# A change to a kernel

A Trainium2 kernel in raw Bass. Each change is traced through the code before it is run; then its result is given, and at the end why.

## The inputs

From the reference program:

~~~python
D_MODEL = 1024
BATCH = 1
SEQ = 256
DEPTH = 1
HEAD_DIM = 64
MOBA_HEADS = 8
MOBA_BLOCK = 256
MOBA_TOPK = 3
MOBA_Q_CHUNK = 16
SWA_Q_HEADS = 8
SWA_KV_HEADS = 2
SWA_WINDOW = 128
MEM_LEN = 256
XATTN_HEADS = 4
XATTN_HEAD_DIM = 128
N_GROUPS = 4
EXPERTS_PER_GROUP = 8
EXPERT_TOPK = 2
D_EXPERT = 256
RMS_EPS = 1e-6
NEG = -1e30
MOBA_WIDTH = MOBA_HEADS * HEAD_DIM
SWA_Q_WIDTH = SWA_Q_HEADS * HEAD_DIM
SWA_KV_WIDTH = SWA_KV_HEADS * HEAD_DIM
IN_SPLITS = (MOBA_WIDTH, MOBA_WIDTH, MOBA_WIDTH,
             SWA_Q_WIDTH, SWA_KV_WIDTH, SWA_KV_WIDTH,
             D_MODEL, D_MODEL)
IN_WIDTH = sum(IN_SPLITS)
kernel_name = "hybrid_moba_swa_gated_hiermoe"
_drawn_inputs = setup_inputs
def setup_inputs(seed: int = 0) -> dict:
    key = jax.random.key(seed)
    ks = jax.random.split(key, 24)
    L, D = DEPTH, D_MODEL
    f32 = jnp.float32
    nrm = lambda k, shape, fan_in: jax.random.normal(k, shape, f32) * (fan_in ** -0.5)
    gain = lambda k, shape: 1.0 + 0.02 * jax.random.normal(k, shape, f32)
    return {
        "x": jax.random.normal(ks[0], (BATCH, SEQ, D), f32),
        "mem": jax.random.normal(ks[1], (BATCH, MEM_LEN, D), f32),
        "mix_norm_g": gain(ks[2], (L, D)),
        "w_in": nrm(ks[3], (L, D, IN_WIDTH), D),
        "moba_out_w": nrm(ks[4], (L, MOBA_WIDTH, D), MOBA_WIDTH),
        "swa_out_w": nrm(ks[5], (L, SWA_Q_WIDTH, D), SWA_Q_WIDTH),
        "swa_sinks": 0.5 * jax.random.normal(ks[6], (L, SWA_Q_HEADS), f32),
        "mix_out_w": nrm(ks[7], (L, D, D), D),
        "xattn_norm_g": gain(ks[8], (L, D)),
        "mem_norm_g": gain(ks[9], (L, D)),
        "xattn_wq": nrm(ks[10], (L, D, XATTN_HEADS * XATTN_HEAD_DIM), D),
        "xattn_wkv": nrm(ks[11], (L, D, 2 * XATTN_HEADS * XATTN_HEAD_DIM), D),
        "xattn_wo": nrm(ks[12], (L, XATTN_HEADS * XATTN_HEAD_DIM, D), XATTN_HEADS * XATTN_HEAD_DIM),
        "ffn_norm_g": gain(ks[13], (L, D)),
        "router_group_w": nrm(ks[14], (L, D, N_GROUPS), D),
        "router_group_b": 0.01 * jax.random.normal(ks[15], (L, N_GROUPS), f32),
        "router_expert_w": nrm(ks[16], (L, D, N_GROUPS * EXPERTS_PER_GROUP), D),
        "router_expert_b": 0.01 * jax.random.normal(ks[17], (L, N_GROUPS * EXPERTS_PER_GROUP), f32),
        "expert_w_gate": nrm(ks[18], (L, N_GROUPS, EXPERTS_PER_GROUP, D, D_EXPERT), D),
        "expert_w_up": nrm(ks[19], (L, N_GROUPS, EXPERTS_PER_GROUP, D, D_EXPERT), D),
        "expert_w_down": nrm(ks[20], (L, N_GROUPS, EXPERTS_PER_GROUP, D_EXPERT, D), D_EXPERT),
        "final_norm_g": gain(ks[21], (D,)),
    }
def setup_inputs(seed=0):
    import zlib
    import numpy as np
    out = dict(_drawn_inputs(seed))
    spreads = {}
    factors = {'xattn_norm_g': 8.0,
     'mem_norm_g': 8.0,
     'router_group_b': 200.0,
     'router_expert_b': 42.488,
     'final_norm_g': 20.814,
     'ffn_norm_g': 8.0}
    for name, (base, spread) in spreads.items():
        noise = np.random.default_rng([zlib.crc32(name.encode()), seed]).standard_normal(out[name].shape)
        drawn = base * np.exp(spread * noise) if base else spread * noise
        out[name] = __import__('jax').numpy.asarray(drawn.astype(out[name].dtype))
    for name, factor in factors.items():
        out[name] = (out[name] * factor).astype(out[name].dtype)
    return out
~~~

## The kernel

This version passes the check below. Parts that the changes do not touch are left out, as marked.

~~~python
from contextlib import ExitStack
import concourse.bass as bass
from concourse import mybir
P = 128
class HalvesByK:
    def __init__(self, first, second, each):
        self.parts, self.each = (first, second), each
    def __getitem__(self, index):
        part, k = divmod(index[1], self.each)
        return self.parts[part][(index[0], k, *index[2:])]
def hybrid_layer(nc, x, mem, mix_norm_g, w_in, moba_out_w, swa_out_w, swa_sinks, mix_out_w, xattn_norm_g,
                 mem_norm_g, xattn_wq, xattn_wkv, xattn_wo, ffn_norm_g, router_group_w, router_group_b,
# ... lines 13 to 17 left out
    T, D = x.shape[1], x.shape[2]
    TT, KD = T // P, D // P
    HD, HEADS, WINDOW = 64, 8, 128
    PAIRS = HEADS // 2
    XH = 4
# ... lines 23 to 25 left out
    NG, EPG = expert_w_gate.shape[1], expert_w_gate.shape[2]
    NE, FE = NG * EPG, expert_w_gate.shape[4]
    KF = FE // P
    WIN = 32
    QE = P // WIN
# ... lines 31 to 34 left out
    CW = 256
    HK = 4
# ... lines 37 to 71 left out
    NC, NH = len(kinds), len(halves)
    at = {k: kinds.index(k) for k in kinds}
# ... lines 74 to 78 left out
    def evac_count(c):
        if kinds[c] in ON_DVE:
            return sum(ON_DVE.get(k, 0) for k in kinds[:c + 1])
        held = 1 if at["vx"] <= c < last["vx"] else 0
        return sum(k not in ON_DVE for k in kinds[:c + 1]) - held - (1 if c >= last["vx"] else 0)
    NW, NS = 3, 3
# ... lines 85 to 104 left out
    with ctx:
# ... lines 106 to 110 left out
        def sb(name, shape, dt, offset=None):
            n = 4
            for s in shape[1:]:
                n *= s
            offset = region((n + 31) // 32 * 32) if offset is None else offset
            return nc.alloc_sbuf_tensor_at(name, shape, dt, offset=offset)
# ... lines 117 to 141 left out
        g_first = sb("g_first", [KD, P], F32, sc_at + 512)
        xprob = sb("xprob", [P, XH, TT, T], F32, sc_at)
        w_at = region(NW * HK * CW * 4)
        w_raw = sb("w_raw", [P, NW, HK, CW], F32, w_at)
        spare_at = region(4096)
        ring_at = [region(8192) for _ in range(NS)]
        w_hi = [sb(f"w_hi{b}", [P, HK, CW], F32R, a) for b, a in enumerate(ring_at)]
        w_lo = [sb(f"w_lo{b}", [P, HK, CW], F32R, a + 4096) for b, a in enumerate(ring_at)]
# ... lines 150 to 152 left out
        h2T_hi = sb("h2T_hi", [P, KD, T], F32R, mix_at)
        h2T_lo = sb("h2T_lo", [P, KD, T], F32R, mix_at + 8192)
        oxT_hi = sb("oxT_hi", [P, XH, T], F32R, mix_at)
        oxT_lo = sb("oxT_lo", [P, XH, T], F32R, mix_at + 8192)
        xpT = sb("xpT", [P, 2, 2 * T], F32, mix_at + 4096)
        h3T = [sb(f"h3T{u}", [P, 2, T], F32, mix_at + (4096, 6144, 12288, 14336)[u]) for u in range(4)]
        xres_at = region(8192)
        xres = sb("xres", [P, TT, D], F32, xres_at)
        slot_at += [mem_at, r3, r3 + 8192, r1, r1 + 8192, r2, r2 + 8192, sc_at, w_at, w_at + 8192, *ring_at,
                    mix_at, mix_at + 8192, xres_at]
        assert len(slot_at) == SLOTS and spare_at == w_at + 12288
        assert all(slot_at[s + 1] == slot_at[s] + 8192 for s in range(SLOTS - 1))
        slot_pairs = [sb(f"moe_pair{s}", [P, 4096], F32, slot_at[2 * s]) for s in range(SLOTS // 2)]
        slots = [slot_pairs[s // 2][:, s % 2 * 2048:(s % 2 + 1) * 2048] for s in range(SLOTS)]
        xn_at = region(8192)
        xn = sb("xn", [P, TT, D], F32, xn_at)
# ... lines 169 to 174 stand in the diff
        y1_sb = sb("y1_sb", [P, 512], F32, own + 2048)
        hid = sb("hid", [P, FE], F32, own + 2048)
        hidT = sb("hidT", [P, KF, P], F32, own + 2048)
        selwT = sb("selwT", [P, T], F32, own + 4096)
        sel = sb("sel", [P, TT, QE, WIN], F32, own + 5120)
        dist = sb("dist", [P, 2, SK], F32, own)
        vx = sb("vx", [P, TT, XH * P], F32, own)
        ones = sb("ones", [P, P], F32, own + 3072)
        below = sb("below", [P, P], F32, own + 3584)
        ones_r = sb("ones_r", [P, P], F32R, own + 4096)
        below_r = sb("below_r", [P, P], F32R, own + 4608)
        wrg = sb("wrg", [P, KD, NG + NE], F32, own + 5120)
# ... lines 187 to 197 left out
                    n *= s
                at += (n + 31) // 32 * 32
                assert at <= end
                return nc.alloc_sbuf_tensor_at(name, shape, dt, offset=at - (n + 31) // 32 * 32)
            return tile
        small = packed(own, own + 2048)
        logit = small("logit", [P, TT, NE])
# ... lines 205 to 215 stand in the diff
        wfirst = small("wfirst", [P, TT, NE])
        cmax, over, nover = small("cmax", [P, 1]), small("over", [P, 8]), small("nover", [P, 1])
        wboth, posm = sb("wboth", [P, TT, NE], F32), sb("posm", [P, TT, NE], F32)
        trips = sb("trips", [P, 1], I32)
        ident = sb("ident", [P, P], F32)
        gains_moe = sb("gains_moe", [P, KH, RUN], F32)
        br_all = sb("br_all", [P, NG + NE], F32)
        iota_e = sb("iota_e", [P, NE], F32)
# ... lines 224 to 227 left out
        br = sb("br", [1, NG + NE], F32, mix_at)
# ... lines 229 to 231 left out
        gains = early("gains", [P, 4, KD])
# ... lines 233 to 239 left out
        PJ, SC, PT, PO = ([ctx.enter_context(nc.psum_tensor(f"{n}{i}", [P, 512], F32)) for i in range(2)]
                          for n in ("proj", "score", "probt", "attno"))
        LOGIT, LISTED, COUNTS = SC[0], SC[1], PT[0]
        ACC = ((PO[0], PJ[1]), (PO[1], PT[1]))
        HID_T, SEL_T = PT[0][:, 0:KF * P], SC[1][:, 0:T]
        LAST_UP = PT[0][:, FE:2 * FE]
        LAST_Y1 = (SC[1][:, 0:CW], PT[0][:, 0:CW])
# ... lines 247 to 253 stand in the diff
        mem_in, first_gain_in, gain_in, small_in, wr_in, fin_in, gm_in = (
            sem(n) for n in ("mem_in", "first_gain_in", "gain_in", "small_in", "wr_in", "fin_in", "gm_in"))
        w_first_in, hi_part, lo_part = (sem(n) for n in ("w_first_in", "hi_part", "lo_part"))
        w_in_sem = [sem(f"w_loaded{i}") for i in range(NW)]
        moe_in = [sem(f"moe_loaded{i}") for i in range(SLOTS)]
        ends_in = [sem(f"first_and_last_loaded{c}") for c in range(MOE_CHUNKS)]
        LAST_LANDED = 48
        last_cols_in = sem("last_columns_loaded")
        c_ident, c_ones, c_misc, c_gain, c_sink = (
            sem(n) for n in ("c_ident", "c_ones", "c_misc", "c_gain", "c_sink"))
        c_gain_ps = sem("c_gain_ps")
        hi_done, lo_done, half_done, ev_act, ev_dve = (
            sem(n) for n in ("hi_done", "lo_done", "half_done", "ev_act", "ev_dve"))
        sq_done, ms_done, rs_done, xn_done, row_ps, row_set = (
            sem(n) for n in ("sq_done", "ms_done", "rs_done", "xn_done", "row_ps", "row_set"))
        nt_ps, nt_hi, nt_lo = (sem(n) for n in ("nt_ps", "nt_hi", "nt_lo"))
        s_ps, s_bias, s_max, s_exp, s_inv, s_norm, pt_ps, pt_sb, pv_ps, mix_hi, mix_lo = (
            sem(n) for n in ("s_ps", "s_bias", "s_max", "s_exp", "s_inv", "s_norm", "pt_ps", "pt_sb", "pv_ps",
                             "mix_hi", "mix_lo"))
        sig_done, mg_part, mg_sum, mg_hi, mg_lo = (
            sem(n) for n in ("sig_done", "mg_part", "mg_sum", "mg_hi", "mg_lo"))
        xscale_set = sem("xscale_set")
        xs_ps, xs_max, xs_exp, xs_inv, xs_norm, xpt_ps, xpt_act, xpt_dve, xpv_ps, ox_hi, ox_lo = (
            sem(n) for n in ("xs_ps", "xs_max", "xs_exp", "xs_inv", "xs_norm", "xpt_ps", "xpt_act", "xpt_dve",
                             "xpv_ps", "ox_hi", "ox_lo"))
        fin_g_ps, fin_g_set, ones_row_set = (sem(n) for n in ("fin_g_ps", "fin_g_set", "ones_row_set"))
        h3_act, h3_dve, r_ew, r_weight, r_posm, r_slots, w_step, logits_ps = (
            sem(n) for n in ("h3_act", "h3_dve", "r_ew", "r_weight", "r_posm", "r_slots", "w_step", "logits_ps"))
        r_step, r_top, r_exp, r_mask, pos_ps, trips_set = (
            sem(n) for n in ("r_step", "r_top", "r_exp", "r_mask", "pos_ps", "trips_set"))
        sel_made, gather_ps, moe_x_sb, selT_ps, selT_sb, chunk_used, silu_done, hid_done = (
            sem(n) for n in ("sel_made", "gather_ps", "moe_x_sb", "selT_ps", "selT_sb", "chunk_used",
                             "silu_done", "hid_done"))
        hidT_ps, hidT_sb, y_act, y_dve, y0_ps = (
# ... lines 288 to 293 stand in the diff
        back_ps = [[sem(f"back_ps{t}{half}") for half in range(2)] for t in range(TT)]
        fin_xg, fin_act, fin_dve, out_done = (sem(n) for n in ("fin_xg", "fin_act", "fin_dve", "out_done"))
        block = ctx.enter_context(nc.Block())
        MEM_NORM, X2_NORM, X3_NORM, FINAL_NORM = 1, 2, 3, 4
        V1 = last["vx"]
        def sq_count(n, t):
            return 2 * n + t + 1 if n in (0, MEM_NORM) else 4 + 4 * (n - X2_NORM) + 3 + t
        STEPS = HEADS + 3
        FIRST_UNDER = 6
        XS_BANKS = (SC[0], SC[1], PO[0], PO[1])
# ... lines 304 to 309 left out
        def _(sp):
            def load_half(g):
                if g >= NW:
                    sp.wait_ge(lo_done, g - NW + 1)
# ... lines 314 to 317 left out
            def load_whole(i, quad):
# ... lines 319 to 324 left out
                sp.dma_start(slots[s][:].unsqueeze(1), src).then_inc(moe_in[s], 16)
            def load_gate_or_up(c, s, e0, arrived):
                kh, j, pair = c // QE, c // 2 % 2, c % 2
                dst = slots[s][:].rearrange("p (e n) -> p e n", e=2)
                for i in range(2):
                    e = e0 + 2 * pair + i
                    sp.dma_start(dst[:, i:i + 1], (wg_v, wu_v)[j][kh, :, e:e + 1, :]).then_inc(arrived, 16)
            def load_down_pair(c, s, e0, arrived):
                kt, pair = divmod(c - GU_CHUNKS, 2)
                dst = slots[s][:].rearrange("p (e d) -> p e d", e=2)
                for i in range(2):
                    e = e0 + 2 * pair + i
                    sp.dma_start(dst[:, i:i + 1], wd_v[kt, :, e:e + 1, :]).then_inc(arrived, 16)
# ... lines 338 to 345 left out
            def load_last(c):
# ... lines 347 to 349 left out
                else:
# ... lines 351 to 353 left out
                    for i in range(parts):
                        col = half * 512 + i * width
                        dst = slots[s][:, i * QE * width:(i + 1) * QE * width].rearrange("p (e d) -> p e d", e=QE)
                        sp.dma_start(dst, wd_v[kt, :, e0:e0 + QE, col:col + width])\
                            .then_inc(last_cols_in if i else ends_in[c], 16)
            for t in range(TT):
                sp.dma_start(xres[:, t], x[0, t * P:(t + 1) * P, :]).then_inc(x_in[t], 16)
# ... lines 361 to 367 left out
            for g in range(NW, NH):
# ... lines 369 to 387 left out
                if g in (2 * last["mix"] + 5, 2 * last["mix"] + 7):
                    sp.wait_ge(half_done, 2 * last["mix"] + 2)
                    load_first(11 + (g - 2 * last["mix"] - 5) // 2)
                if g == 2 * at["vx"] + 5:
                    sp.wait_ge(half_done, 2 * at["vx"] + 2)
                    load_first(13)
            assert prefetched == 8
            sp.wait_ge(half_done, 2 * V1 + 2)
# ... lines 396 to 398 left out
            sp.wait_ge(lo_done, NH - 1)
            load_first(16)
            sp.wait_ge(lo_done, NH)
            load_first(17)
            for b in range(NS):
                sp.wait_ge(half_done, NH - NS + b + 1)
                load_first(18 + b)
            sp.wait_ge(logits_ps, 1)
# ... lines 407 to 409 left out
            sp.wait_ge(res_copied, 1)
# ... lines 411 to 429 left out
        def _(pool):
            pool.memset(ident[:], 0.0).then_inc(c_misc, 1)
# ... lines 432 to 459 left out
            pool.tensor_copy(ones_r[:], ones[:]).then_inc(c_misc, 1)
            pool.tensor_copy(below_r[:], below[:]).then_inc(c_misc, 1)
            def inverse_root(n):
                for t in range(TT):
                    pool.wait_ge(ms_done, 2 * n + t + 1)
                    pool.tensor_tensor(rnorm[:, n, t:t + 1], mean_eps[:, n, t:t + 1], mhalf[:, 0:1], ALU.pow)\
                        .then_inc(rs_done, 1)
# ... lines 467 to 494 left out
            for t in range(TT):
# ... lines 496 to 500 left out
                pool.tensor_tensor(wboth[:, t], wboth[:, t], wfirst[:, t], ALU.add).then_inc(r_weight, 1)
            inverse_root(FINAL_NORM)
        @block.scalar
        def _(act):
            act.dma_start(g_first[:], mix_norm_g[0].rearrange("(k p) -> k p", p=P)).then_inc(first_gain_in, 16)
            for i, g in enumerate((mem_norm_g, xattn_norm_g, ffn_norm_g)):
                act.dma_start(g_rows[i * KD:(i + 1) * KD, :], g[0].rearrange("(k p) -> k p", p=P)).then_inc(gain_in, 16)
# ... lines 508 to 511 left out
            act.dma_start(br[:, 0:NG], router_group_b).then_inc(small_in, 16)
            act.dma_start(br[:, NG:NG + NE], router_expert_b).then_inc(small_in, 16)
# ... lines 514 to 524 left out
            def unit_hi(n, hi, u):
                act.wait_ge(nt_ps, 4 * n + u + 1)
# ... lines 527 to 531 left out
            def split_hi(g):
# ... lines 533 to 535 left out
                if g >= NS:
                    act.wait_ge(half_done, g - NS + 1)
                act.activation(w_hi[g % NS][:], w_raw[:, g % NW], ACT.Copy).then_inc(hi_done, 1)
            def evacuate(c):
                k, i, src = kinds[c], kinds[:c].count(kinds[c]), PJ[c % 2]
                two = src[:].rearrange("p (a n) -> p a n", a=2)
                act.wait_ge(half_done, 2 * c + 2)
# ... lines 543 to 547 left out
            def evacuate_values():
                act.wait_ge(half_done, 2 * last["va"] + 2)
                for t in range(TT):
                    act.wait_ge(rs_done, t + 1)
                    act.activation(va[:, t], VA_BANKS[t][:], ACT.Copy, scale=rnorm[:, 0, t:t + 1]).then_inc(ev_act, 1)
# ... lines 553 to 563 left out
            def prob_out(j):
# ... lines 565 to 567 left out
                for hh in range(2):
                    act.activation(probT[:, hh], PT[hh][:, 0:SK], ACT.Copy).then_inc(pt_sb, 1)
            def mix_out_hi(j):
                act.wait_ge(pv_ps, j + 1)
                act.activation(mixT_hi[:, j], PO[j % 2][:, 0:T], ACT.Copy).then_inc(mix_hi, 1)
# ... lines 573 to 577 left out
            act.activation(w_hi[0][:, 0:2], w_raw[:, 0, 0:2], ACT.Copy).then_inc(hi_part, 1)
            unit_hi(0, hT_hi, 1)
            act.wait_ge(w_in_sem[0], 16)
            act.activation(w_hi[0][:, 2:4], w_raw[:, 0, 2:4], ACT.Copy).then_inc(hi_done, 1)
            act.wait_ge(w_in_sem[1], 16)
            act.activation(w_hi[1][:, 0:2], w_raw[:, 1, 0:2], ACT.Copy).then_inc(hi_part, 1)
            unit_hi(0, hT_hi, 2)
            act.activation(w_hi[1][:, 2:4], w_raw[:, 1, 2:4], ACT.Copy).then_inc(hi_done, 1)
# ... lines 586 to 617 left out
            act.wait_ge(ev_dve, evac_count(last["gate"]))
            sigmoids(0)
            def merged_hi(m):
                act.wait_ge(mg_sum, m + 1)
                act.activation(mgT_hi[:, 2 * m:2 * m + 2], gates[:, 2 * m:2 * m + 2], ACT.Copy).then_inc(mg_hi, 1)
# ... lines 623 to 648 left out
            act.wait_ge(ev_dve, evac_count(last["mix"]))
# ... lines 650 to 666 left out
            act.wait_ge(half_done, 2 * V1 + 2)
            act.activation(vx[:, 0], VX_BANKS[0][:], ACT.Copy).then_inc(ev_act, 1)
            def ox_out_hi(h):
                act.wait_ge(xpv_ps, h + 1)
                act.activation(oxT_hi[:, h], PO[h % 2][:, 0:T], ACT.Copy).then_inc(ox_hi, 1)
            for h in range(XH):
                if h % 2 == 0:
# ... lines 674 to 676 left out
                    act.activation(xpT[:, 0], XT_BANKS[0][:], ACT.Copy).then_inc(xpt_act, 1)
# ... lines 678 to 681 left out
            split_hi(2 * V1 + 5)
            def h3_out(u):
                act.wait_ge(nt_ps, 4 * X3_NORM + u + 1)
                act.activation(h3T[u][:], NT_BANKS3[u][:].rearrange("p (k q) -> p k q", k=2),
                               ACT.Copy).then_inc(h3_act, 1)
            h3_out(0)
            act.wait_ge(ev_dve, evac_count(NC - 1) - 2)
# ... lines 689 to 700 stand in the diff
                    act.activation(dst, src, ACT.Copy, scale=rnorm[:, X3_NORM, t:t + 1]).then_inc(xg_done, 1)
            act.wait_ge(r_top, 2)
            for t in range(TT):
                act.activation(g_exp[:, t], g_log[:, t, 0:NG], ACT.Exp, bias=g_neg[:, t:t + 1],
                               accum_out=g_sum[:, t:t + 1]).then_inc(r_exp, 1)
            for t in range(TT):
                act.activation(e2[:, t:t + 1], e_top[:, t, 1:2], ACT.Exp, bias=e_neg[:, t:t + 1]).then_inc(r_exp, 1)
            def expert_quad(n, gate_chunks=GU_CHUNKS):
                act.wait_ge(chunk_used, n * MOE_CHUNKS + gate_chunks)
                act.activation(hid[:], PJ[0][:, 0:FE], ACT.Silu).then_inc(silu_done, 1)
                act.wait_ge(hidT_ps, n + 1)
                act.activation(hidT[:], HID_T.rearrange("p (k s) -> p k s", k=KF), ACT.Copy).then_inc(hidT_sb, 1)
                act.wait_ge(y0_ps, n + 1)
                act.activation(y0_sb[:], SC[0][:], ACT.Copy).then_inc(y_act, 1)
# ... lines 715 to 723 left out
            for half in range(2):
                for t in range(TT):
                    act.wait_ge(back_ps[t][half], more * 2 + 4)
                    squares(FINAL_NORM, ACC[t][half][:], t, half, fin_rows)
            for t in range(TT):
                act.wait_ge(fin_xg, t + 1)
                act.wait_ge(rs_done, 2 * FINAL_NORM + t + 1)
# ... lines 731 to 735 left out
        def _(dve):
            def means(n, t):
                dve.wait_ge(sq_done, sq_count(n, t))
                dve.tensor_scalar(mean_eps[:, n, t:t + 1], mean_sq[:, n, t, 0:1], mean_sq[:, n, t, 1:2], EPS,
                                  ALU.add, ALU.add).then_inc(ms_done, 1)
            def normalise(n, src, tiles=range(TT)):
                for t in range(TT):
                    means(n, t)
                for t in tiles:
                    dve.wait_ge(rs_done, 2 * n + t + 1)
# ... lines 746 to 754 left out
            def split_lo(g):
# ... lines 756 to 758 left out
                dve.tensor_tensor(w_lo[g % NS][:], w_raw[:, g % NW], w_hi[g % NS][:].bitcast(F32), ALU.subtract)\
                    .then_inc(lo_done, 1)
            def bias_and_max(j):
# ... lines 762 to 765 left out
                for hh in range(2):
                    h = 2 * (j % PAIRS) + hh
                    dve.scalar_tensor_tensor(out=scores[:, b, hh], in0=dist[:, int(swa)], scalar=2.0 ** -(h + 1),
                                             in1=SC[hh][:, 0:SK], op0=ALU.mult, op1=ALU.add).then_inc(s_bias, 1)
# ... lines 770 to 785 left out
            def inverse_sums(j):
                b = j % 2
                dve.wait_ge(s_exp, s_exp_count(j))
                if j >= PAIRS:
                    dve.tensor_tensor(rsum[:, b], rsum[:, b], sink_exp[:, b], ALU.add).then_inc(c_sink, 1)
# ... lines 791 to 797 left out
            def evacuate(c):
                k, i, src = kinds[c], kinds[:c].count(kinds[c]), PJ[c % 2]
                two = src[:].rearrange("p (a n) -> p a n", a=2)
                rows = rnorm_row[:].unsqueeze(1).broadcast_to([P, 2, T])
                dve.wait_ge(half_done, 2 * c + 2)
# ... lines 803 to 815 left out
                op.then_inc(ev_dve, 1)
            dve.wait_ge(c_gain_ps, 1)
            dve.tensor_copy(gains[:, 0], PO[0][:, 0:KD]).then_inc(c_gain, 1)
            def part_lo(g, part):
                cols = slice(2 * part, 2 * part + 2)
                dve.wait_ge((hi_part, hi_done)[part], g + 1)
                dve.tensor_tensor(w_lo[g][:, cols], w_raw[:, g, cols], w_hi[g][:, cols].bitcast(F32), ALU.subtract)\
                    .then_inc((lo_part, lo_done)[part], 1)
# ... lines 824 to 832 left out
            for c in range(FIRST_UNDER):
# ... lines 834 to 838 left out
                if c == 0:
                    dve.wait_ge(row_ps, 1)
                    dve.tensor_copy(rnorm_row[:], PO[1][:, T:2 * T]).then_inc(row_set, 1)
# ... lines 842 to 847 left out
                    dve.tensor_copy(br_all[:], consts[:, HEADS:HEADS + NG + NE]).then_inc(c_gain, 1)
# ... lines 849 to 877 left out
            for m in range(4):
# ... lines 879 to 881 left out
                dve.wait_ge(half_done, 2 * c + 1)
# ... lines 883 to 888 left out
                dve.wait_ge(half_done, 2 * c + 2)
                dve.tensor_tensor(gb, gb, PT[c % 2][:].rearrange("p (a n) -> p a n", a=2), ALU.mult)\
                    .then_inc(ev_dve, 1)
                dve.wait_ge(mg_part, m + 1)
                dve.wait_ge(ev_dve, evac_count(c))
                dve.tensor_tensor(ga, ga, gb, ALU.add).then_inc(mg_sum, 1)
            def add_residual(src, col):
                dst = xres[:, :, col:col + CW]
                dve.tensor_tensor(dst, dst, src[:].rearrange("p (t n) -> p t n", t=TT), ALU.add).then_inc(ev_dve, 1)
            def add_mixed(banks, col):
                for t in range(TT):
                    dst = xres[:, t, col:col + 512]
                    dve.tensor_tensor(dst, dst, banks[t][:], ALU.add).then_inc(ev_dve, 1)
# ... lines 902 to 907 left out
            for d in range(2):
# ... lines 909 to 913 left out
                dve.wait_ge(half_done, 2 * c + 4)
# ... lines 915 to 923 left out
            dve.wait_ge(rs_done, 2 * (X2_NORM + 1))
# ... lines 925 to 947 left out
            dve.wait_ge(half_done, 2 * V1 + 2)
            dve.tensor_copy(vx[:, 1], VX_BANKS[1][:]).then_inc(vx_set, 1)
            def ox_out_lo(h):
                dve.wait_ge(ox_hi, h + 1)
                dve.tensor_tensor(oxT_lo[:, h], PO[h % 2][:, 0:T], oxT_hi[:, h].bitcast(F32), ALU.subtract)\
# ... lines 953 to 955 left out
                    dve.wait_ge(xpt_ps, h + 1)
                    if h > 1:
                        dve.wait_ge(xpv_ps, h - 1)
                    dve.tensor_copy(xpT[:, 1], XT_BANKS[1][:]).then_inc(xpt_dve, 1)
                    ox_out_lo(h - 1)
                elif h:
                    ox_out_lo(h - 1)
# ... lines 963 to 981 stand in the diff
                steps[0] += 1
                for t in ts:
                    done[t] = steps[0]
            def after(ts):
                dve.wait_ge(r_step, max(done[t] for t in ts))
            both_tiles = range(TT)
            mark(both_tiles, dve.memset(g_log[:], BIG))
            after(both_tiles)
            dve.wait_ge(rs_done, 2 * (X3_NORM + 1))
            dve.wait_ge(logits_ps, 1)
            for t in range(TT):
                mark([t], dve.scalar_tensor_tensor(out=g_log[:, t, 0:NG], in0=LOGIT[:, t * 64:t * 64 + NG],
                                                   scalar=rnorm[:, X3_NORM, t:t + 1], in1=br_all[:, 0:NG],
                                                   op0=ALU.mult, op1=ALU.add))
            for t in range(TT):
                after([t])
                mark([t], dve.max(g_top[:, t], g_log[:, t]))
            for t in range(TT):
                dve.scalar_tensor_tensor(out=logit[:, t], in0=LOGIT[:, t * 64 + NG:t * 64 + NG + NE],
                                         scalar=rnorm[:, X3_NORM, t:t + 1], in1=br_all[:, NG:NG + NE],
                                         op0=ALU.mult, op1=ALU.add)
            for t in range(TT):
# ... lines 1004 to 1013 stand in the diff
                                                      scalar=BIG, in1=logit[:].rearrange("p t (g e) -> p t g e", g=NG),
                                                      op0=ALU.mult, op1=ALU.add))
            for t in range(TT):
                after([t])
                mark([t], dve.max(e_top[:, t], e_log[:, t].rearrange("p g e -> p (g e)")))
            for t in range(TT):
# ... lines 1020 to 1035 stand in the diff
                .then_inc(r_posm, 1)
            dve.wait_ge(r_posm, 1)
            iota_s = iota_place[:].unsqueeze(1).unsqueeze(1).broadcast_to([P, TT, QE, WIN])
            def one_hots(experts):
# ... lines 1040 to 1045 stand in the diff
            mark(both_tiles, dve.tensor_scalar(over[:, 0:ROUNDS - 1], iota_e[:, 1:ROUNDS], float(WIN), cmax[:],
                                               ALU.mult, ALU.is_lt))
            after(both_tiles)
            mark(both_tiles, dve.tensor_reduce(nover[:], over[:, 0:ROUNDS - 1], axis=AX.X, op=ALU.add))
            after(both_tiles)
            dve.tensor_scalar(trips[:], nover[:], float(ROUND_PAIRS), float(ROUND_PAIRS - 2), ALU.mult, ALU.add).then_inc(trips_set, 1)
            dve.wait_ge(r_exp, 2 * TT)
            mark(both_tiles, dve.scalar_tensor_tensor(out=den[:], in0=e2[:], scalar=1.0, in1=g_sum[:], op0=ALU.add,
                                                      op1=ALU.mult))
            after(both_tiles)
            mark(both_tiles, dve.reciprocal(ew[:, 0], den[:]))
            after(both_tiles)
# ... lines 1058 to 1060 left out
            def expert_quad(n, experts, next_experts=None, up=PJ[0][:, FE:2 * FE]):
                for u in range(4):
                    pair = slice(u % 2 * 2, u % 2 * 2 + 2)
                    dve.wait_ge(gather_ps, n * 4 + u + 1)
                    dve.tensor_tensor(moe_x[:, pair],
                                      SC[u % 2][:, 0:2 * P].rearrange("p (k s) -> p k s", k=2),
                                      gains_moe[:, u // 2, pair].unsqueeze(2)
                                      .broadcast_to([P, 2, P]), ALU.mult).then_inc(moe_x_sb, 1)
                dve.wait_ge(r_weight, TT)
                dve.tensor_tensor(sel[:], sel[:], wboth[:, :, experts].unsqueeze(3)
                                  .broadcast_to([P, TT, QE, WIN]), ALU.mult).then_inc(sel_made, 1)
                dve.tensor_scalar(posm[:, :, experts], posm[:, :, experts], -float(WIN), None, ALU.add)\
# ... lines 1073 to 1081 left out
                if next_experts is None:
                    for h in range(2):
                        dve.wait_ge(fin_g_ps, h + 1)
                        dve.tensor_copy(fin_g[:, h * 512:(h + 1) * 512], PJ[0][:]).then_inc(fin_g_set, 1)
                    for i in range(2):
                        dve.wait_ge(y1_ps, i + 1)
                        dve.tensor_copy(y1_last[:, i * CW:(i + 1) * CW], LAST_Y1[i]).then_inc(y1_sb_set, 1)
                    return
                dve.wait_ge(chunk_used, n * MOE_CHUNKS + MOE_CHUNKS)
                dve.tensor_copy(y1_sb[:], SC[1][:]).then_inc(y_dve, 1)
# ... lines 1092 to 1103 left out
            for t in range(TT):
                dve.wait_ge(sq_done, sq_count(X3_NORM, TT - 1) + t + 1)
# ... lines 1106 to 1109 left out
            for t in range(TT):
                dve.wait_ge(rs_done, 2 * FINAL_NORM + t + 1)
# ... lines 1112 to 1114 left out
        def _(pe):
# ... lines 1116 to 1121 left out
            def transpose_normalised(ready):
                for units in ((0, 1), (2, 3)):
                    for t in range(TT):
                        pe.wait_ge(*ready[t])
                        for u in units:
                            op = transpose_unit(NT_BANKS, xn, u, t)
                            if t == TT - 1:
                                op.then_inc(nt_ps, 1)
            def transpose_residual(banks, u, added_count):
                pe.wait_ge(ev_dve, added_count)
                for t in range(TT):
                    op = transpose_unit(banks, xres, u, t)
                op.then_inc(nt_ps, 1)
            def product(ps, a, b, start, stop):
                pe.matmul(ps, a[0], b[0], start=start, stop=False, skip_group_check=True)
                pe.matmul(ps, a[0], b[1], start=False, stop=False, skip_group_check=True)
                return pe.matmul(ps, a[1], b[0], start=False, stop=stop, skip_group_check=True)
            def half_chunk(g, hi, lo, ready=None, before=0, tiles=1):
                c, h = divmod(g, 2)
                kind, b = kinds[c], g % NS
                own = kind in ("merge", "xo")
                ps = PT[c % 2] if own and h else PJ[c % 2]
                if h == 0 and c >= 2:
                    e = bank_user_before(c)
                    pe.wait_ge(ev_dve if kinds[e] in ON_DVE else ev_act, evac_count(e))
                if g == 2 * at["merge"] + 1:
                    pe.wait_ge(nt_lo, 4 * MEM_NORM + 2)
                pe.wait_ge(lo_part if g < 2 else lo_done, g + 1)
                k0 = {"merge": h * HK, "xo": 0}.get(kind, h * HK)
                opens, closes = own or h == 0, own or h == 1
                for k in range(HK):
                    if ready is not None and k % tiles == 0:
                        pe.wait_ge(ready, before + (k0 + k) // tiles + 1)
                    if g < 2 and k == 2:
                        pe.wait_ge(lo_done, g + 1)
                    for j in range(2):
                        W = (w_hi[b][:, k], w_lo[b][:, k])
                        wcol = [w[:, j * P:(j + 1) * P] for w in W]
                        X = (hi[:, k0 + k], lo[:, k0 + k])
                        xcol = [v[:, j * P:(j + 1) * P] for v in X]
                        start, stop = opens and k == 0 and j == 0, closes and k == HK - 1
                        if kind in ("va", "vx", "mix", "xo"):
                            op = product(ps[:, j * T:(j + 1) * T], xcol, W, start, stop)
                        else:
                            op = product(ps[:, j * T:(j + 1) * T], wcol, X, start, stop)
                op.then_inc(half_done, 1)
            def wide_quarter(g, banks, hi, lo, ready=None):
                kind, b = kinds[g // 2], g % NS
                i = (g - 2 * at[kind]) % 4
                pe.wait_ge(lo_done, g + 1)
# ... lines 1172 to 1174 left out
                for k in range(2):
                    X = (hi[:, 2 * i + k], lo[:, 2 * i + k])
# ... lines 1177 to 1179 left out
                op.then_inc(half_done, 1)
            def pair_scores(j):
                swa, i = divmod(j, PAIRS)
                pe.wait_ge(ev_dve, evac_count(at["kvb"] if swa else at["ka"] + i // 2))
# ... lines 1184 to 1186 left out
                for tt in range(TT):
                    for hh in range(2):
                        rows = slice(hh * HD, (hh + 1) * HD)
# ... lines 1190 to 1204 left out
            def pair_values(j):
# ... lines 1206 to 1208 left out
                else:
                    pe.wait_ge(ev_act, evac_count(last["va"]))
# ... lines 1211 to 1230 left out
            pe.transpose(PO[0][:, 0:KD], g_first[:], ident[0:KD, 0:KD]).then_inc(c_gain_ps, 1)
            for t in range(TT):
                pe.wait_ge(x_in[t], 16)
                for u in range(4):
                    op = transpose_unit(NT_BANKS, xres, u, t)
                    if t == TT - 1:
                        op.then_inc(nt_ps, 1)
                warm(PJ[1], WARM[1 + t])
            for g in range(2 * FIRST_UNDER):
# ... lines 1240 to 1248 left out
                if g == 2:
# ... lines 1250 to 1258 left out
                    pe.wait_ge(rs_done, TT)
# ... lines 1260 to 1263 left out
            for i in range(STEPS):
# ... lines 1265 to 1270 left out
                if c == at["kvb"] + 1:
                    pe.wait_ge(ev_dve, evac_count(at["kvb"]))
# ... lines 1273 to 1303 left out
            def x_scores(h):
                pe.wait_ge(ev_act, evac_count((at["qx"], last["qx"])[h // 2]))
# ... lines 1306 to 1315 left out
            def x_transposes(h):
                pe.wait_ge(xs_norm, 2 * h + 2)
                for mt in range(2):
                    for tt in range(TT):
                        op = pe.transpose(XT_BANKS[h % 2][:, mt * T + tt * P:mt * T + (tt + 1) * P],
                                          xprob[:, h, tt, mt * P:(mt + 1) * P], ident[:])
                op.then_inc(xpt_ps, 1)
            def x_values(h):
# ... lines 1324 to 1326 left out
                for mt in range(2):
                    op = pe.matmul(PO[h % 2][:, 0:T], vx[:, mt, h * P:(h + 1) * P], xpT[:, h % 2, mt * T:(mt + 1) * T],
# ... lines 1329 to 1331 left out
            for h in range(XH):
                if h + 1 < XH:
                    x_transposes(h + 1)
                if h == 0:
                    pe.wait_ge(ev_act, evac_count(last["vx"]))
                    pe.wait_ge(vx_set, 1)
                x_values(h)
            X = 2 * at["xo"]
# ... lines 1340 to 1380 stand in the diff
                        op = pe.matmul(SC[k // 2 % 2][:, (k % 2) * P:(k % 2 + 1) * P], xg[:, t, k * P:(k + 1) * P],
                                       sel[:, t].rearrange("p e s -> p (e s)"), start=t == 0, stop=t == TT - 1)
                    if k % 2 == 1:
                        op.then_inc(gather_ps, 1)
            pe.wait_ge(xg_done, 2 * TT)
            pe.wait_ge(sel_made, 1)
            gather(0)
            def gate_up_first():
                for c in range(GU_CHUNKS):
# ... lines 1390 to 1395 left out
                    for r in range(FIRST_RUN):
                        k = FIRST_RUN * pair + r
                        for e in range(QE):
                            op = pe.matmul(PJ[0][e * WIN:(e + 1) * WIN, j * FE:(j + 1) * FE],
                                           moe_x[:, k % 4, e * WIN:(e + 1) * WIN], w[:, e, r], start=c == 0 and r == 0,
                                           stop=k == KD - 1, skip_group_check=True)
                    op.then_inc(chunk_used, 1)
            def gate_up_by_columns(q, n, arrived, up):
                for kh in range(KH):
                    if kh == 1:
                        gather(1)
                    for j in range(2):
# ... lines 1408 to 1411 left out
                        for r in range(RUN):
# ... lines 1413 to 1415 left out
                            for e in range(QE):
                                s = slot_of_chunk(q * MOE_CHUNKS + kh * QE + 2 * j + e // 2)
                                w = slots[s][:].rearrange("p (e r f) -> p e r f", e=2, r=RUN)
                                op = pe.matmul((PJ[0][:, 0:FE], up)[j][e * WIN:(e + 1) * WIN],
                                               moe_x[:, k % 4, e * WIN:(e + 1) * WIN], w[:, e % 2, r],
                                               start=k == 0 and (j == 0 or q == LAST_QUAD), stop=k == KD - 1,
                                               skip_group_check=True)
# ... lines 1423 to 1489 left out
            def back_to_tokens(t, half):
                pe.matmul(ACC[t][half][:], selwT[:, t * P:(t + 1) * P], (y0_sb, y1_sb)[half][:], start=False,
                          stop=True, skip_group_check=True).then_inc(back_ps[t][half], 1)
# ... lines 1493 to 1587 left out
~~~

## The check

Each version is built for the chip and then run in the instruction-level simulator with its race detector on. The run must end, and the outputs must be finite and agree with the reference within bounds. A version can fail by a data race, a semaphore race, a deadlock, NaN or inf, wrong values, a read of memory that it has not written, or a refusal by the build. The simulator fills memory that was never written with NaN and refuses most reads of bytes that still belong to an earlier tile. The race detector takes semaphore waits and drains, with what follows from them, as order. Queue order serves between TensorE's matmuls and transposes, except in the row-tile case below; on another engine it does not order a compute instruction's write after an earlier compute instruction's read, whatever the distance. It also counts as data races, when nothing orders them, two engines on one PSUM bank and 32-partition quadrant, reads included; two matmuls from different row tiles of one tiling mode into one bank and quadrant; and two Pool instructions in which different Q7 cores both read or both write the same 16 partitions, the cores being counted from each operand's start partition. A wait on an engine's compute instruction covers its earlier compute instructions. Most reads of SBUF or PSUM bytes last written under another tensor's name are refused, padding included.

## Change 1, to the kernel above

~~~diff
--- before.py
+++ after.py
@@ -169,6 +169,7 @@
         qx = sb("qx", [P, XH, T], F32, xn_at)
         kx = sb("kx", [P, XH, T], F32, xn_at + 4096)
         xg = sb("xg", [P, TT, D], F32, xn_at)
+        early_logits = sb("early_logits", [P, T], F32, xn_at + 4096)
         own = region(6272)
         moe_x = sb("moe_x", [P, 4, P], F32, own)
         y0_sb = sb("y0_sb", [P, 512], F32, own)
@@ -205,11 +206,10 @@
         g_log = small("g_log", [P, TT, 8])
         g_top, e_top = small("g_top", [P, TT, 8]), small("e_top", [P, TT, 8])
         g_idx, e_idx = small("g_idx", [P, TT, 8], U32), small("e_idx", [P, TT, 8], U32)
-        g_idf = small("g_idf", [P, TT, 8])
         g_exp, g_sum, g_neg = small("g_exp", [P, TT, 4]), small("g_sum", [P, TT]), small("g_neg", [P, TT])
         other, e_log = small("other", [P, TT, NG]), small("e_log", [P, TT, NG, EPG])
         e_neg, e2 = small("e_neg", [P, TT]), small("e2", [P, TT])
-        picked, both = small("picked", [P, TT, 2, NE]), small("both", [P, TT, NE], F32R)
+        picked, both = small("picked", [P, TT, 2, NE], F32R), small("both", [P, TT, NE], F32R)
         small = packed(own + 3072, own + 4096)
         den, ew = small("den", [P, TT]), small("ew", [P, 2, TT])
         e_idf = small("e_idf", [P, TT, 8])
@@ -247,7 +247,9 @@
         NT_BANKS = (PT[0], PT[1], SC[0], SC[1])
         VA_BANKS, VX_BANKS, XT_BANKS = PO, PT, PJ
         MIX_BANKS = (PO, SC)
-        NT_BANKS3 = (SC[0], SC[1], PT[1], PO[1])
+        NT_BANKS3 = (SC[0], SC[1], PT[1])
+        LAST_NT, LAST_XO = (PO[1], SC[1]), (PT[0], PJ[1])
+        EARLY = PJ[0]
         def sem(name):
             return ctx.enter_context(nc.semaphore(name))
         x_in = [sem(f"x_in{t}") for t in range(TT)]
@@ -288,6 +290,7 @@
             sem(n) for n in ("hidT_ps", "hidT_sb", "y_act", "y_dve", "y0_ps"))
         y1_ps, y1_sb_set = sem("y1_ps"), sem("y1_sb_set")
         vx_set = sem("vx_set")
+        xo_tile_ps, early_ps, early_set = sem("xo_tile_ps"), sem("early_logits_ps"), sem("early_logits_set")
         vbt_ps, vb_set = sem("vbt_ps"), sem("vb_set")
         slots_moved = sem("slots_moved")
         xg_done, res_copied = sem("xg_done"), sem("res_copied")
@@ -689,12 +692,16 @@
             for t in range(TT):
                 row_squares(X3_NORM, xres, t, 0)
             h3_out(2)
-            act.wait_ge(ev_dve, evac_count(NC - 1))
-            for t in range(TT):
+            for t in range(TT):
+                act.wait_ge(ev_dve, evac_count(NC - 1) + t)
                 row_squares(X3_NORM, xres, t, 1)
-            for t in range(TT):
-                act.wait_ge(rs_done, 2 * X3_NORM + t + 1)
-                for h in range(2):
+            act.wait_ge(early_ps, 1)
+            act.activation(early_logits[0:64 + NG + NE], EARLY[0:64 + NG + NE, 0:T], ACT.Copy).then_inc(early_set, 1)
+            for h in range(2):
+                for t in range(TT):
+                    act.wait_ge(rs_done, 2 * X3_NORM + t + 1)
+                    if t and not h:
+                        act.wait_ge(logits_ps, 1)
                     runs = slice(h * RUN, (h + 1) * RUN)
                     src = xres[:, t].rearrange("p (q r) -> p r q", r=KD)[:, runs]
                     dst = xg[:, t].rearrange("p (r q) -> p r q", r=KD)[:, runs]
@@ -963,19 +970,28 @@
             ox_out_lo(XH - 1)
             split_lo(2 * V1 + 4)
             split_lo(2 * V1 + 5)
-            def h3_out(u):
-                dve.wait_ge(nt_ps, 4 * X3_NORM + u + 1)
-                dve.tensor_copy(h3T[u][:], NT_BANKS3[u][:].rearrange("p (k q) -> p k q", k=2))\
-                    .then_inc(h3_dve, 1)
-            for m in range(4):
+            for m in range(3):
                 c, half = at["xo"] + m // 2, m % 2
                 dve.wait_ge(half_done, 2 * c + half + 1)
                 add_residual((PT if half else PJ)[c % 2], m * CW)
-                if m == 2:
-                    h3_out(1)
-            h3_out(3)
+            dve.wait_ge(nt_ps, 4 * X3_NORM + 2)
+            dve.tensor_copy(h3T[1][:], NT_BANKS3[1][:].rearrange("p (k q) -> p k q", k=2)).then_inc(h3_dve, 1)
+            def last_h3_out(t):
+                tokens = slice(t * P, (t + 1) * P)
+                dve.wait_ge(nt_ps, 4 * X3_NORM + 4 + t)
+                dve.tensor_copy(h3T[3][:, :, tokens], LAST_NT[t][:].rearrange("p (k q) -> p k q", k=2)[:, :, tokens])\
+                    .then_inc(h3_dve, 1)
+            for t in range(TT):
+                if t:
+                    dve.wait_ge(half_done, NH)
+                else:
+                    dve.wait_ge(xo_tile_ps, 1)
+                dst = xres[:, t, 3 * CW:]
+                dve.tensor_tensor(dst, dst, LAST_XO[t][:, 0:CW], ALU.add).then_inc(ev_dve, 1)
+            last_h3_out(0)
             for t in range(TT):
                 means(X3_NORM, t)
+            last_h3_out(1)
             steps, done = [0], [0] * TT
             def mark(ts, op):
                 op.then_inc(r_step, 1)
@@ -1004,10 +1020,8 @@
                 after([t])
                 mark([t], dve.max_index(g_idx[:, t], g_top[:, t], g_log[:, t]))
             after(both_tiles)
-            mark(both_tiles, dve.tensor_copy(g_idf[:], g_idx[:]))
-            after(both_tiles)
             mark(both_tiles, dve.tensor_tensor(other[:], iota_e[:, 0:NG].unsqueeze(1).broadcast_to([P, TT, NG]),
-                                               g_idf[:, :, 0:1].broadcast_to([P, TT, NG]), ALU.not_equal))
+                                               g_idx[:, :, 0:1].broadcast_to([P, TT, NG]), ALU.not_equal))
             after(both_tiles)
             mark(both_tiles, dve.scalar_tensor_tensor(out=e_log[:],
                                                       in0=other[:].unsqueeze(3).broadcast_to([P, TT, NG, EPG]),
@@ -1020,16 +1034,15 @@
                 after([t])
                 mark([t], dve.max_index(e_idx[:, t], e_top[:, t], e_log[:, t].rearrange("p g e -> p (g e)")))
             after(both_tiles)
-            mark(both_tiles, dve.tensor_copy(e_idf[:], e_idx[:]))
-            after(both_tiles)
-            mark(both_tiles, dve.tensor_tensor(
+            dve.tensor_tensor(
                 picked[:], iota_e[:].unsqueeze(1).unsqueeze(1).broadcast_to([P, TT, 2, NE]),
-                e_idf[:, :, 0:2].unsqueeze(3).broadcast_to([P, TT, 2, NE]), ALU.is_equal))
-            after(both_tiles)
-            dve.tensor_tensor(both[:], picked[:, :, 0], picked[:, :, 1], ALU.add).then_inc(r_mask, 1)
+                e_idx[:, :, 0:2].unsqueeze(3).broadcast_to([P, TT, 2, NE]), ALU.is_equal).then_inc(r_mask, 1)
+            dve.wait_ge(r_mask, 1)
+            dve.tensor_tensor(both[:], picked[:, :, 0].bitcast(F32), picked[:, :, 1].bitcast(F32), ALU.add)\
+                .then_inc(r_mask, 1)
             dve.tensor_scalar(g_neg[:], g_top[:, :, 0], -1.0, None, ALU.mult).then_inc(r_top, 1)
             dve.tensor_scalar(e_neg[:], e_top[:, :, 0], -1.0, None, ALU.mult).then_inc(r_top, 1)
-            dve.wait_ge(r_mask, 1)
+            dve.wait_ge(r_mask, 2)
             dve.wait_ge(pos_ps, 1)
             dve.scalar_tensor_tensor(out=posm[:], in0=LISTED[:, 0:TT * NE].rearrange("p (t e) -> p t e", t=TT),
                                      scalar=float(UNLISTED), in1=both[:].bitcast(F32), op0=ALU.add, op1=ALU.mult)\
@@ -1040,6 +1053,7 @@
                 dve.tensor_tensor(sel[:], posm[:, :, experts].unsqueeze(3).broadcast_to([P, TT, QE, WIN]),
                                   iota_s, ALU.is_equal).then_inc(sel_made, 1)
             one_hots(slice(0, QE))
+            dve.tensor_copy(e_idf[:], e_idx[:])
             dve.wait_ge(pos_ps, 2)
             mark(both_tiles, dve.tensor_reduce(cmax[:], COUNTS[:, 0:NE], axis=AX.X, op=ALU.max))
             after(both_tiles)
@@ -1340,41 +1354,75 @@
             half_chunk(X, oxT_hi, oxT_lo, ox_lo, 0, 1)
             half_chunk(X + 1, oxT_hi, oxT_lo)
             half_chunk(X + 2, oxT_hi, oxT_lo)
+            def last_xo_tile(t):
+                b = (X + 3) % NS
+                for k in range(HK):
+                    op = product(LAST_XO[t][:, 0:CW], [v[:, k, t * P:(t + 1) * P] for v in (oxT_hi, oxT_lo)],
+                                 (w_hi[b][:, k], w_lo[b][:, k]), k == 0, k == HK - 1)
+                return op
+            def last_transposes(t):
+                pe.wait_ge(ev_dve, evac_count(NC - 1) + t)
+                for i in range(2):
+                    k = KD - 2 + i
+                    op = pe.transpose(LAST_NT[t][:, i * T + t * P:i * T + (t + 1) * P], xres[:, t, k * P:(k + 1) * P],
+                                      ident[:])
+                op.then_inc(nt_ps, 1)
+            def early_pair(u):
+                for i in range(2):
+                    op = pe.matmul(EARLY[i * 64:i * 64 + NG + NE, 0:T], wrg[:, 2 * u + i], h3T[u][:, i], start=u == 0,
+                                   stop=u == 2, skip_group_check=True)
+                return op
+            def token_logits(t):
+                return LOGIT[:, t * 64:t * 64 + NG + NE]
+            def last_logits(t):
+                for i in range(2):
+                    op = pe.matmul(token_logits(t), h3T[3][:, i, t * P:(t + 1) * P], wrg[:, KD - 2 + i],
+                                   start=t == 0 and i == 0, stop=t == 1 and i == 1, skip_group_check=True)
+                return op
             transpose_residual(NT_BANKS3, 0, evac_count(NC - 1) - 3)
             transpose_residual(NT_BANKS3, 1, evac_count(NC - 1) - 2)
-            half_chunk(X + 3, oxT_hi, oxT_lo)
+            pe.wait_ge(lo_done, NH)
+            last_xo_tile(0).then_inc(xo_tile_ps, 1)
             transpose_residual(NT_BANKS3, 2, evac_count(NC - 1) - 1)
-            def logits(ks):
-                for k in ks:
-                    for t in range(TT):
-                        op = pe.matmul(LOGIT[:, t * 64:t * 64 + NG + NE], h3T[k // 2][:, k % 2, t * P:(t + 1) * P], wrg[:, k],
-                                       start=k == 0 and t == 0, stop=k == KD - 1, skip_group_check=True)
-                return op
+            last_xo_tile(1).then_inc(half_done, 1)
+            last_transposes(0)
             pe.wait_ge(h3_act, 1)
-            logits((0, 1))
-            transpose_residual(NT_BANKS3, 3, evac_count(NC - 1))
+            early_pair(0)
             pe.wait_ge(h3_dve, 1)
-            logits((2, 3))
+            early_pair(1)
             pe.wait_ge(h3_act, 2)
-            logits((4, 5))
+            early_pair(2).then_inc(early_ps, 1)
+            last_transposes(1)
             pe.wait_ge(h3_dve, 2)
-            logits((6, 7)).then_inc(logits_ps, 1)
-            def copy_residual(half):
-                for t in range(TT):
-                    op = pe.matmul(ACC[t][half][:], ident[:], xres[:, t, half * 512:(half + 1) * 512], start=True,
-                                   stop=True)
-                return op
+            last_logits(0)
+            pe.wait_ge(early_set, 1)
+            for t in range(TT):
+                for i in range(2):
+                    rows = slice(i * 64, i * 64 + NG + NE)
+                    pe.matmul(token_logits(t), early_logits[rows, t * P:(t + 1) * P], ident[rows, rows], start=False,
+                              stop=t == 0 and i == 1, skip_group_check=True)
+            pe.wait_ge(h3_dve, 3)
+            last_logits(1).then_inc(logits_ps, 1)
+            def copy_residual(t, half):
+                return pe.matmul(ACC[t][half][:], ident[:], xres[:, t, half * 512:(half + 1) * 512], start=True,
+                                 stop=True)
             pe.wait_ge(sq_done, sq_count(X3_NORM, TT - 1))
-            copy_residual(0)
-            copy_residual(1).then_inc(res_copied, 1)
+            copy_residual(0, 0)
+            copy_residual(1, 0)
+            copy_residual(0, 1)
             pe.wait_ge(c_misc, 17)
             pe.wait_ge(r_mask, 1)
-            flat = both[:].rearrange("p t e -> p (t e)")
-            pe.matmul(LISTED[:, 0:2 * NE], below_r[:], flat, start=True, stop=False, skip_group_check=True)
-            pe.matmul(LISTED[:, NE:2 * NE], ones_r[:], both[:, 0], start=False, stop=True, skip_group_check=True)\
-                .then_inc(pos_ps, 1)
+            listed = LISTED[:, 0:2 * NE].rearrange("p (t e) -> p t e", t=TT)
+            for i in range(2):
+                pe.matmul(listed, below_r[:], picked[:, :, i], start=i == 0, stop=False, skip_group_check=True)
+            for i in range(2):
+                op = pe.matmul(LISTED[:, NE:2 * NE], ones_r[:], picked[:, 0, i], start=False, stop=i == 1,
+                               skip_group_check=True)
+            op.then_inc(pos_ps, 1)
+            pe.wait_ge(r_mask, 2)
             pe.matmul(COUNTS[:, 0:NE], ones_r[:], both[:, 0], start=True, stop=False)
             pe.matmul(COUNTS[:, 0:NE], ones_r[:], both[:, 1], start=False, stop=True).then_inc(pos_ps, 1)
+            copy_residual(1, 1).then_inc(res_copied, 1)
             def gather(half):
                 for k in range(half * 4, half * 4 + 4):
                     for t in range(TT):
~~~

### Trace

1. Hunks in order:
- `early_logits` [P,256] F32 at `xn_at + 4096`, inside `xn`, `kx` and `xg`.
- `g_idf` goes; `picked` becomes F32R.
- `NT_BANKS3` loses its fourth bank; `LAST_NT`, `LAST_XO`, `EARLY` are named.
- Semaphores `xo_tile_ps`, `early_ps`, `early_set` are added.
- ACT: squares per tile, the copy of `EARLY`, `xg` by half then tile with a wait on `logits_ps`.
- DVE: three column adds, then two tile adds, and `last_h3_out`.
- Routing: U32 indices are compared directly, `r_mask` counts to 2, and the `e_idf` copy moves later.
- PE: split last xo half, transposed early logits, token logits by identity, split residual copies, `LISTED` from `picked`.

2. Does `early_logits` collide with `xg`? It takes 256*4 = 1024 bytes from `xn_at + 4096`, which is the start of `xg[:, 1]`. ACT writes it, then `xg` for h=0,t=0 (bytes below 4096), then waits `logits_ps` 1 before h=0,t=1. PE's reads of `early_logits` precede the `last_logits(1)` matmul that raises `logits_ps`. The wait closes it. Older users of those bytes (`kx`) were consumed by the score matmuls, long before the PE work that raises `early_ps`.

3. `ACT.Copy` reads `EARLY[0:100]`, but `early_pair` writes rows 0:36 and 64:100 only. Are rows 36:64 unwritten? `EARLY` is `PJ[0]`, the same tensor that the chunks filled over 128 partitions, and a start flag clears bits, not data (the Trainium skill, PSUM page). The values are old and finite. PE later reads only rows 0:36 and 64:100 of `early_logits`. Closed.

4. `early_pair`: K=128, M=36, outputs at partitions 0 and 64. The zero regions round to 64 partitions, so quadrants 0-1 and 2-3; the two `start=u == 0` matmuls do not clear each other. Both use the full row span, so these are column tiles, not row tiles. u=0,1,2 accumulate six k values, and the even and odd halves stay in separate rows.

5. Bank parity: the former half X+3 lay in `PT[(c+1)%2]`, while unit 2's transposes went to `PT[1]` before that half was drained, so X+3 lay in `PT[0]` and `at["xo"]` is odd. Hence m=0 uses `PJ[1]`, m=1 `PT[1]`, m=2 `PJ[0]`. `last_xo_tile(0)` goes to `PT[0]`, free. `last_xo_tile(1)` goes to `PJ[1]`, after the wait `evac_count(NC - 1) - 3` that covers m=0. `EARLY` in `PJ[0]` comes after `last_transposes(0)`, whose wait on `evac_count(NC - 1)` covers m=2. Unit 2 into `PT[1]` waits for the third add, past m=1. All ordered.

6. Counts on `ev_dve`: formerly four adds ended at `evac_count(NC - 1)`. Now three adds reach it minus 1, tile 0 reaches it, and tile 1 reaches plus 1. ACT and `last_transposes(t)` wait for `+ t`, which matches. `nt_ps` rises 1,2,3 by units 0-2 and 4,5 by `last_transposes`; `last_h3_out(t)` waits 4+t. `h3_dve` is 1, 2, 3 for unit 1, tile 0, tile 1; PE waits for 1, 2 and 3.

7. Could the waits close a cycle? DVE tile 0 needs `xo_tile_ps`, raised before unit 2. `early_ps` needs `h3_act` 2, which ACT gives before its own wait on `early_ps`. ACT's wait on `logits_ps` needs only `early_set`, already issued, and DVE's third copy. No cycle appears.

8. `LAST_NT[1]` is `SC[1]`, which also held unit 1. `last_transposes(1)` waits for DVE's tile-1 add, which follows the copy of `h3T[1]` in the DVE stream; a wait on an engine's compute instruction covers its earlier compute instructions. `PO[1]` was drained by `ox_lo` before X.

9. The token logits: `LOGIT` is `SC[0]`. `last_logits(0)` starts the bank with K=128. Then, after `pe.wait_ge(early_set, 1)`, the loop runs:
- t=0,i=0: stationary `early_logits[0:36, 0:128]`, moving `ident[0:36, 0:36]`, output `SC[0][:, 0:36]`.
- t=0,i=1: stationary `early_logits[64:100, 0:128]`, moving `ident[64:100, 64:100]`, same output.
- t=1,i=0 and t=1,i=1: the same two row ranges, output `SC[0][:, 64:100]`.
The arithmetic is right: bits set for t=0 add, clear bits for t=1 overwrite then add.

10. Are the two row ranges ordered? A contraction of 36 rows needs a 64-row tile, so rows 0:36 sit at row position 0 and rows 64:100 at row position 64. The row position comes from where the operands start in SBUF (the Trainium skill, TensorE page). These are two row tiles of one 64x128 tiling mode. Both outputs cover 128 partitions, so all four quadrants of one 2 KiB bank. The loop has no wait between i=0 and i=1, nor between t=0,i=1 and t=1,i=0; the only wait is before the loop.

11. Does queue order save it? The PSUM page of the Trainium skill states that two TensorE writes from different row tiles into one bank and quadrant collide and that software must synchronise them; measured results include error 1004 at 4 or more fp32 columns. Here there are 36. The check likewise names this pair as a data race and excepts row tiles from queue order. By contrast `early_pair` splits by column tile, so the same idea is safe there and unsafe here.

12. Remaining places. `picked` is written by DVE as F32R and read by PE after `r_mask` 1; `both` is read after `r_mask` 2. `listed` sees below·(p0+p1) for both tiles, then ones·(p0+p1) of tile 0 onto tile 1: same sum. `copy_residual(0, 1)` in `PJ[1]` waits `sq_done`, past the tile-1 add; `copy_residual(1, 1)` in `PT[1]` follows `h3_act` 2. `COUNTS` in `PT[0]` follows the tile-0 add. `e_idf` readers are left out, but later marked DVE steps can cover its copy.

13. Ranking: the unordered row-tile pair in step 10 exists on every schedule, since nothing separates adjacent PE instructions. No earlier fault was found; other accesses closed on named waits. The forecast is a data race reported on `SC[0]` in the token logits.

Verdict before the run: it fails with a data race (chance of passing: 6 in 100).

### Result

The version failed with a data race.

~~~text
PsumBankConflict: PSUM bank conflict (core 0): PE WRITE(score0) and the earlier PE WRITE(score0) both use PSUM bank 2, partitions 0-31, and nothing orders them: the earlier instruction is PE instruction #1627 and engine PE is only synchronized with PE instructions through #1622. PSUM collision: two Tensor Engine matmuls from different row tiles (stationary operands at SBUF partitions 0 and 64, tiling mode 64x128) write the same PSUM bank quadrant (partitions 0-127 and 0-127) without ordering. The PE array runs different row tiles of one tiling mode concurrently; on trn2 this is NRT error 1004 (PSUM_COLLISION) at 4 or more fp32 columns per matmul and silently wrong sums at 1-2 columns.
Prior Instruction I-3846 :  PE Matmult wait:S[early_logits_set]>=1 out=[dt.float32@score0_set:[[512, 128], [1, 36]]] in=[dt.float32@ident_153_set:[[128, 36], [1, 36]], dt.float32@early_logits_107_set:[[256, 36], [1, 128]]] start_tensor_calc=False stop_tensor_calc=False tile_size=(64, 128) tile_position=(0, 0) 
Current Instruction I-3847 :  PE Matmult out=[dt.float32@score0_set:[[512, 128], [1, 36]]] in=[dt.float32@ident_153_set+8256:[[128, 36], [1, 36]], dt.float32@early_logits_107_set+16384:[[256, 36], [1, 128]]] start_tensor_calc=False stop_tensor_calc=True tile_size=(64, 128) tile_position=(64, 0) 
~~~

## Trying a fix

Steps 9 to 11 found it. Instructions I-3846 and I-3847 are the i=0 and i=1 matmuls for t=0, with row positions 0 and 64 in mode 64x128, both writing 36 columns of `score0`. This repair orders the two row ranges; running both token tiles per range leaves one crossing to guard.

~~~diff
--- before.py
+++ after.py
@@ -1397,9 +1397,13 @@
             last_logits(0)
             pe.wait_ge(early_set, 1)
-            for t in range(TT):
-                for i in range(2):
-                    rows = slice(i * 64, i * 64 + NG + NE)
-                    pe.matmul(token_logits(t), early_logits[rows, t * P:(t + 1) * P], ident[rows, rows], start=False,
-                              stop=t == 0 and i == 1, skip_group_check=True)
+            for i in range(2):
+                rows = slice(i * 64, i * 64 + NG + NE)
+                if i:
+                    pe.wait_ge(xo_tile_ps, 2)
+                for t in range(TT):
+                    op = pe.matmul(token_logits(t), early_logits[rows, t * P:(t + 1) * P], ident[rows, rows],
+                                   start=False, stop=t == 0 and i == 1, skip_group_check=True)
+                if i == 0:
+                    op.then_inc(xo_tile_ps, 1)
             pe.wait_ge(h3_dve, 3)
             last_logits(1).then_inc(logits_ps, 1)
~~~

Both row-0 matmuls finish before the row-64 pair starts, because the second increment of `xo_tile_ps` sits on the last of them and PE waits for 2. DVE's wait for 1 precedes that increment through its tile adds and `last_transposes(1)`, so the reused count is safe. Token tile 1 still overwrites clear bits, then adds. The remaining risk is a later fault in routing or in left-out readers of `e_idf`, hidden until now. Chance of passing: 84 in 100.

The patched version passed the check.

The run confirms that one wait between the row-0 pair and the row-64 pair orders all four token-logit matmuls for the check; the patched version was not run on a chip. The patch cures the fault. It gives up the overlap of the two row tiles, and `xo_tile_ps` now counts two events. The early logits of the change stay whole. No other place of this kind shows in the printed lines.

## Why change 1 failed

The deciding rule is on the Trainium skill's PSUM page and in the check's text: matmuls from different row tiles of one mode may not write one bank and quadrant at the same time, and queue order does not separate them. A chip would be harmed: that page records error 1004 at 4 or more fp32 columns. The earlier `logits` contracted over all 128 partitions, so it formed no row tiles, and that protected it.

The trace in hindsight. The forecast before the run was right, by the real cause. Steps 10 and 11 decided it.

Step 8 errs in "`PO[1]` was drained by `ox_lo` before X": `half_chunk(X, oxT_hi, oxT_lo, ox_lo, 0, 1)` takes its waits inside X, reaching `ox_lo` 4 only at k=3. That is still ahead of `last_transposes(0)`, so nothing follows from it.

Step 12 left the `e_idf` readers to left-out lines ("can cover its copy"). Step 5's parity was inferred, since `kinds` is not printed. The pass of the patched version brought no complaint in the simulator about either.

To carry over. When a matmul is narrowed to a partition slice of its operands, work out the row tile from the slice's start and height, and check whether any other matmul of the same tiling mode at another row position, adjacent or not, writes the same PSUM bank and quadrant with no semaphore wait, chain of waits or explicit drain that orders the two.
